# Earlier prefetch and hi/lo split of the output-projection weights, and the modulation-row broadcast moved to the first output phase

A Trainium2 kernel in raw Bass, reviewed for correctness before it was run.

## The reference

~~~python
import jax, jax.numpy as jnp
from jax import lax
import numpy as np
D_MODEL = 1024
BATCH = 1
SEQ = 1024
DEPTH = 1
D_CONV_A = D_MODEL
D_CONV_B = D_MODEL
K_SHORT = 3
K_CONF = 31
D_IN = 3 * D_CONV_A + 2 * D_CONV_B + 2 * D_MODEL
N_GROUPS = 4
EXPERTS_PER_GROUP = 8
N_EXPERTS = N_GROUPS * EXPERTS_PER_GROUP
TOP_K = 2
D_EXPERT = D_MODEL // 2
BLOCK_ROWS = 128
RMS_EPS = 1e-6
LN_EPS = 1e-5
kernel_name = "hybrid_shortconv_conformer_hmoe_block"
def rmsnorm(x, g):
    xf = x.astype(jnp.float32)
    y = xf * lax.rsqrt(jnp.mean(xf * xf, axis=-1, keepdims=True) + RMS_EPS)
    return (y * g.astype(jnp.float32)).astype(x.dtype)
def layernorm(x, g, b):
    xf = x.astype(jnp.float32)
    mu = jnp.mean(xf, axis=-1, keepdims=True)
    var = jnp.mean(jnp.square(xf - mu), axis=-1, keepdims=True)
    y = (xf - mu) * lax.rsqrt(var + LN_EPS)
    return (y * g.astype(jnp.float32) + b.astype(jnp.float32)).astype(x.dtype)
def depthwise_conv(x, w):
    k = w.shape[0]
    pad = k // 2
    return lax.conv_general_dilated(
        x, w[:, None, :].astype(x.dtype), window_strides=(1,), padding=[(pad, pad)],
        dimension_numbers=("NWC", "WIO", "NWC"), feature_group_count=x.shape[-1])
def mixer_sublayer(h, w_in, conv_a, w_a_out, conv_b, b_conv_b, ln_g, ln_b, w_b_out, w_o):
    z = h @ w_in
    cuts = np.cumsum([D_CONV_A, D_CONV_A, D_CONV_A, D_CONV_B, D_CONV_B, D_MODEL]).tolist()
    b_a, c_a, x_a, u_b, v_b, g_a, g_b = jnp.split(z, cuts, axis=-1)
    y_a = (b_a * depthwise_conv(c_a * x_a, conv_a)) @ w_a_out
    u = u_b * jax.nn.sigmoid(v_b)
    u = depthwise_conv(u, conv_b) + b_conv_b
    u = jax.nn.silu(layernorm(u, ln_g, ln_b))
    y_b = u @ w_b_out
    m = jax.nn.sigmoid(g_a) * y_a + jax.nn.sigmoid(g_b) * y_b
    return m @ w_o
def hier_moe(h, w_rg, b_rg, w_re, b_re, w_gate, w_up, w_down):
    bsz, s, d = h.shape
    xt = h.reshape(-1, d)
    n = xt.shape[0]
    lg = (xt @ w_rg).astype(jnp.float32) + b_rg.astype(jnp.float32)
    pg = jax.nn.softmax(lg, axis=-1)
    g_idx = jnp.argmax(lg, axis=-1)
    g_prob = jnp.take_along_axis(pg, g_idx[:, None], axis=-1)
    le = ((xt @ w_re).astype(jnp.float32) + b_re.astype(jnp.float32)).reshape(
        n, N_GROUPS, EXPERTS_PER_GROUP)
    le = jnp.take_along_axis(le, g_idx[:, None, None], axis=1)[:, 0]
    top_l, top_i = lax.top_k(le, TOP_K)
    top_p = jax.nn.softmax(top_l, axis=-1)
    weight = (g_prob * top_p).reshape(-1)
    expert = (g_idx[:, None] * EXPERTS_PER_GROUP + top_i).reshape(-1).astype(jnp.int32)
    token = jnp.repeat(jnp.arange(n, dtype=jnp.int32), TOP_K)
    order = jnp.argsort(expert)
    e_sorted = expert[order]
    t_sorted = token[order]
    w_sorted = weight[order]
    counts = jnp.bincount(expert, length=N_EXPERTS)
    padded = ((counts + BLOCK_ROWS - 1) // BLOCK_ROWS) * BLOCK_ROWS
    start = jnp.cumsum(counts) - counts
    pend = jnp.cumsum(padded)
    pstart = pend - padded
    rank = jnp.arange(n * TOP_K, dtype=jnp.int32) - start[e_sorted]
    dest = pstart[e_sorted] + rank
    n_rows = ((n * TOP_K + BLOCK_ROWS - 1) // BLOCK_ROWS) * BLOCK_ROWS + N_EXPERTS * BLOCK_ROWS
    n_blocks = n_rows // BLOCK_ROWS
    tok_buf = jnp.zeros((n_rows,), jnp.int32).at[dest].set(t_sorted)
    w_buf = jnp.zeros((n_rows,), jnp.float32).at[dest].set(w_sorted)
    blk_e = jnp.minimum(
        jnp.searchsorted(pend, jnp.arange(n_blocks) * BLOCK_ROWS, side="right"),
        N_EXPERTS - 1).astype(jnp.int32)
    xb = xt[tok_buf].reshape(n_blocks, BLOCK_ROWS, d)
    def expert_block(args):
        xblk, e = args
        a = xblk @ w_gate[e]
        u = xblk @ w_up[e]
        return (jax.nn.silu(a) * u) @ w_down[e]
    yb = lax.map(expert_block, (xb, blk_e)).reshape(n_rows, d)
    yb = yb * w_buf[:, None].astype(yb.dtype)
    out = jnp.zeros_like(xt).at[tok_buf].add(yb)
    return out.reshape(bsz, s, d)
def setup_inputs(seed: int = 0) -> dict:
    key = jax.random.key(seed)
    ks = jax.random.split(key, 24)
    D, L = D_MODEL, DEPTH
    def nrm(k, shape, scale):
        return jax.random.normal(k, shape, jnp.float32) * scale
    return {
        "x": nrm(ks[0], (BATCH, SEQ, D), 1.0),
        "c": nrm(ks[1], (BATCH, D), 1.0),
        "w_ada": nrm(ks[2], (L, D, 6 * D), 0.5 * D ** -0.5),
        "b_ada": nrm(ks[3], (L, 6 * D), 0.02),
        "g_norm1": 1.0 + nrm(ks[4], (L, D), 0.05),
        "w_in": nrm(ks[5], (L, D, D_IN), D ** -0.5),
        "conv_a": nrm(ks[6], (L, K_SHORT, D_CONV_A), K_SHORT ** -0.5),
        "w_a_out": nrm(ks[7], (L, D_CONV_A, D), D_CONV_A ** -0.5),
        "conv_b": nrm(ks[8], (L, K_CONF, D_CONV_B), K_CONF ** -0.5),
        "b_conv_b": nrm(ks[9], (L, D_CONV_B), 0.02),
        "ln_conv_g": 1.0 + nrm(ks[10], (L, D_CONV_B), 0.05),
        "ln_conv_b": nrm(ks[11], (L, D_CONV_B), 0.02),
        "w_b_out": nrm(ks[12], (L, D_CONV_B, D), D_CONV_B ** -0.5),
        "w_o": nrm(ks[13], (L, D, D), D ** -0.5),
        "g_norm2": 1.0 + nrm(ks[14], (L, D), 0.05),
        "w_router_g": nrm(ks[15], (L, D, N_GROUPS), D ** -0.5),
        "b_router_g": nrm(ks[16], (L, N_GROUPS), 0.01),
        "w_router_e": nrm(ks[17], (L, D, N_EXPERTS), D ** -0.5),
        "b_router_e": nrm(ks[18], (L, N_EXPERTS), 0.01),
        "w_gate": nrm(ks[19], (L, N_EXPERTS, D, D_EXPERT), D ** -0.5),
        "w_up": nrm(ks[20], (L, N_EXPERTS, D, D_EXPERT), D ** -0.5),
        "w_down": nrm(ks[21], (L, N_EXPERTS, D_EXPERT, D), D_EXPERT ** -0.5),
        "g_final": 1.0 + nrm(ks[22], (D,), 0.05),
    }
def reference(x, c, w_ada, b_ada, g_norm1, w_in, conv_a, w_a_out, conv_b, b_conv_b,
              ln_conv_g, ln_conv_b, w_b_out, w_o, g_norm2, w_router_g, b_router_g,
              w_router_e, b_router_e, w_gate, w_up, w_down, g_final):
    for l in range(DEPTH):
        mod = jax.nn.silu(c) @ w_ada[l] + b_ada[l]
        sh1, sc1, gt1, sh2, sc2, gt2 = jnp.split(mod[:, None, :], 6, axis=-1)
        h = rmsnorm(x, g_norm1[l]) * (1.0 + sc1) + sh1
        x = x + gt1 * mixer_sublayer(h, w_in[l], conv_a[l], w_a_out[l], conv_b[l], b_conv_b[l],
                                     ln_conv_g[l], ln_conv_b[l], w_b_out[l], w_o[l])
        h = rmsnorm(x, g_norm2[l]) * (1.0 + sc2) + sh2
        x = x + gt2 * hier_moe(h, w_router_g[l], b_router_g[l], w_router_e[l], b_router_e[l],
                               w_gate[l], w_up[l], w_down[l])
    return rmsnorm(x, g_final)
_drawn_inputs = setup_inputs
def setup_inputs(seed=0):
    import zlib
    import numpy as np
    out = dict(_drawn_inputs(seed))
    spreads = {}
    factors = {'b_conv_b': 8.0,
     'ln_conv_g': 6.513,
     'ln_conv_b': 8.0,
     'g_norm2': 3.245,
     'b_router_g': 8.0,
     'b_router_e': 6.962}
    for name, (base, spread) in spreads.items():
        noise = np.random.default_rng([zlib.crc32(name.encode()), seed]).standard_normal(out[name].shape)
        drawn = base * np.exp(spread * noise) if base else spread * noise
        out[name] = __import__('jax').numpy.asarray(drawn.astype(out[name].dtype))
    for name, factor in factors.items():
        out[name] = (out[name] * factor).astype(out[name].dtype)
    return out
~~~

## The kernel before

This version passed the check below.

Parts that the change does not touch are left out, as marked.

~~~python
from contextlib import ExitStack
import numpy as np
import concourse.bass as bass
from concourse import mybir
F32 = mybir.dt.float32
F32R = mybir.dt.float32r
I32 = mybir.dt.int32
ALU = mybir.AluOpType
ACT = mybir.ActivationFunctionType
AX_X = mybir.AxisListType.X
P = 128
RMS_EPS = 1e-6
LN_EPS = 1e-5
NEG = -3.0e38
KINDS = ["conf_gate", "conf_value", "short_c", "short_x", "short_b", "gate_a", "gate_b"]
W_IN_GROUP = {"short_b": 0, "short_c": 1, "short_x": 2, "conf_value": 3, "conf_gate": 4, "gate_a": 5, "gate_b": 6}
NK = len(KINDS)
W_SLOT = [0, 1, 2, 0, 1, 2, 1]
W_TURN = [0, 0, 0, 1, 1, 1, 2]
W_BACK = [4, 2, 4, 3, 3, 3, 2]
W_PER_ROUND = [2, 3, 2]
PS_SLOT = [0, 1, 2, 3, 0, 1, 2]
ROW_CONV_A, ROW_BIAS_B, ROW_LN_G, ROW_LN_B, ROW_G1, ROW_SH, ROW_SC, ROW_C = 31, 34, 35, 36, 37, 38, 39, 40
N_ROWS = 41
CREDIT_SLAB = NK
CREDIT_ACT_EVAC = 4
CREDIT_DVE_EVAC = 3
CREDIT_FREE = 1
CREDIT_STORE = 2
CREDIT_Y = 1
CREDIT_HID = 1
def slab_turn(n):
    j = n - 8 * NK
    slot = j % 3
    before = [8 * NK - 4, 8 * NK - 1, 8 * NK - 2][j] if j < 3 else n - 3
    return slot, 8 * W_PER_ROUND[slot] + j // 3, before
def encoder_block(nc, x, c, w_ada, b_ada, g_norm1, w_in, conv_a, w_a_out, conv_b, b_conv_b, ln_g, ln_b,
                  w_b_out, w_o, g_norm2, w_rg, b_rg, w_re, b_re, w_gate, w_up, w_down, g_final, out):
    S, D = x.shape
    KT = D // P
    NT = S // P
    H = S // 2
    KB, KA = conv_b.shape[0], conv_a.shape[0]
    PAD_B, PAD_A = KB // 2, KA // 2
    NG = w_rg.shape[1]
    NE = w_re.shape[1]
    EPG = NE // NG
    F = w_gate.shape[2]
    FT = F // P
    PAIRS = 2 * S
    NBLK = PAIRS // P + NE
    NR = NG + NE
    assert D == S == 1024 and KT == 8 and NT == 8 and F == 512 and NBLK % 2 == 0
    with ExitStack() as ctx:
# ... lines 55 to 78 left out
        ln_sw0 = at("ln_sw0", oBl + 6 * T4, [P, S], F32)
        c_sb = at("c_sb", oBl + T4, [P, S], F32)
        cx = at("cx", oBl + 2 * T4, [P, S + 2 * PAD_A], F32)
        conv_acc_a = at("conv_acc_a", oBl + 3 * T4 + 32, [P, S], F32)
        conv_acc_b = at("conv_acc_b", oBl + 4 * T4 + 32, [P, S], F32)
        gate_st = at("gate_st", oBl + 5 * T4 + 32, [P, 2, S], F32)
        w_raw = at("w_raw", oW, [P, 3, KT * P], F32)
        w_hi = at("w_hi", oW + 3 * T4, [P, 3, KT * P], F32R)
        w_lo = at("w_lo", oW + 6 * T4, [P, 3, KT * P], F32R)
        stream = at("stream", oS, [P, 4, D], F32)
        rows = at("rows", oR, [P, 4, D], F32)
        GT1, SH2, A2, GT2 = range(4)
        top = [oM]
        def small(name, shape, dtype=F32):
            n = int(np.prod(shape[1:])) * 4
            t = at(name, top[0], shape, dtype)
            top[0] += (n + 31) // 32 * 32
            return t
        glu_w = S + 2 * PAD_B
        glu = small("glu", [P, glu_w])
# ... lines 99 to 167 left out
        NCH = 6
# ... lines 169 to 184 left out
        ps = ctx.enter_context(nc.psum_tensor("ps", [P, 4, S], F32))
        def dram(name, shape, dtype=F32):
            return nc.dram_tensor(name, shape, dtype, kind="Internal").ap()
# ... lines 188 to 192 left out
        def sem(name):
            return ctx.enter_context(nc.semaphore(name))
# ... lines 195 to 204 left out
        s_ssq, s_rstd, s_xn, s_xT, s_xTev = sem("ssq"), sem("rstd_x"), sem("xn_ready"), sem("xT_ps"), sem("xnT_ready")
        s_macc, s_modc, s_h, s_hhi, s_hlo = sem("macc1_ready"), sem("modc_ps"), sem("h_f32"), sem("h_hi"), sem("h_lo")
        sp_a, sp_g = sem("short_spilled"), [sem("gate_a_spilled"), sem("gate_b_spilled")]
        s_ahi, s_alo = sem("short_hi"), sem("short_lo")
        s_conf, s_mean, s_cent, s_sq, s_var = sem("conf_ready"), sem("mean_ps"), sem("centred"), sem("squared"), sem("var_ps")
        s_ln, s_lsig, s_sw, s_bhi, s_blo = sem("ln_t"), sem("ln_sig"), sem("swish"), sem("conf_hi"), sem("conf_lo")
        ev2 = sem("evac_out")
        s_ma, sp_ma = sem("ma_ready"), sem("ma_spilled")
        s_m, s_mhi, s_mlo = sem("m_f32"), sem("m_hi"), sem("m_lo")
        s_bc, s_bcev, s_bcdv = sem("rows_ps"), sem("rows_act"), sem("rows_dve")
        s_ohi, s_olo = sem("wo_hi"), sem("wo_lo")
        pe_o, s_x1, s_ss3, s_h2 = sem("pe_o"), sem("x1_ready"), sem("ssq3"), sem("h2_ready")
        sp_x1, sp_h2, s_h2T, s_h2Tc, s_lg, s_lgev = (sem("x1_spilled"), sem("h2_spilled"), sem("h2T_ps"), sem("h2T_sb"),
                                                     sem("logits_ps"), sem("logits_sb"))
        s_exp, s_mask, s_rank, s_tab, s_pos = sem("exp_ready"), sem("mask_ready"), sem("rank_ps"), sem("tab_ready"), sem("pos_ready")
        s_e = sem("exp_in")
        s_nb, s_start, s_pend, s_cmp, s_tabp = sem("blocks_ready"), sem("starts_ps"), sem("ends_ps"), sem("ends_cmp"), sem("tab_ps")
        s_ohr, s_inv = sem("one_hot_rows"), sem("inverse_ps")
        e_full = [sem(f"expert_full{i}") for i in range(NCH)]
        gu_hi, gu_lo, gu_used = sem("gu_hi"), sem("gu_lo"), sem("gu_used")
        d_hi, d_lo, d_used = sem("down_hi"), sem("down_lo"), sem("down_used")
# ... lines 226 to 240 left out
        block = ctx.enter_context(nc.Block())
        LN_STEPS = {4: [0, 1], 5: [2, 3, 4], 6: [5, 6, 7]}
        M_ADA1 = 0
        M_ADA2 = M_ADA1 + 2 * KT
        M_A = M_ADA2 + 4 * KT
        M_GA = M_A + KT
        M_GB = M_GA + KT
        M_G2 = M_GB + 2 * KT
        M_WO = M_G2 + 1
        M_XR = M_WO + KT
        def tile(m):
            return stream[:, m % 4, :]
        def load_tile(sp, m, src):
            if m >= 4:
                sp.wait_ge(st_free[m % 4], m // 4)
            sp.dma_start(tile(m), src).then_inc(st_full[m % 4], 16)
        def wait_tile(eng, m):
            eng.wait_ge(st_full[m % 4], 16 * (m // 4 + 1))
        def slab_in(kind, ch):
            col = W_IN_GROUP[kind] * D
            return w_in[:, bass.ds(ch * P + col, P)].rearrange("(k p) n -> p k n", p=P)
        def slab_out(n):
            j = n - NK * KT
            w = w_a_out if j < KT else w_b_out
            return w[:, j % KT * P:(j % KT + 1) * P].rearrange("(k p) n -> p k n", p=P)
        raw3 = w_raw[:].rearrange("p s (k n) -> p s k n", k=KT)
        @block.sync
        def _(sp):
            def held(s, value):
                sp.wait_ge(s, value)
                sp.sem_inc(sp_step, 1)
            for src, r, n in ((conv_b, 0, KB), (conv_a, ROW_CONV_A, KA), (b_conv_b, ROW_BIAS_B, 1), (ln_g, ROW_LN_G, 1),
                              (ln_b, ROW_LN_B, 1), (g_norm1, ROW_G1, 1), (b_ada[0:2], ROW_SH, 2), (c, ROW_C, 1)):
                sp.dma_start(prow[r:r + n, :], src).then_inc(s_par, 16)
            for i in range(NT):
                sp.dma_start(xn[:, i, :], x[i * P:(i + 1) * P, :]).then_inc(x_full[i], 16)
                for q in range(2):
                    load_tile(sp, M_ADA1 + 2 * i + q, w_ada[i * P:(i + 1) * P, q * D:(q + 1) * D])
            sp.wait_ge(s_const, 1)
            sp.dma_start(rows[0:1, :, :], b_ada[2:6].unsqueeze(0)).then_inc(s_rows_in, 16)
            sp.wait_ge(s_cols, 2)
            with sp.Fori(0, KT) as ch:
                for kind in range(NK):
                    s = W_SLOT[kind]
                    held(w_lo_done, ch * NK + (kind - W_BACK[kind] + 1 + CREDIT_SLAB))
                    sp.dma_start(raw3[:, s], slab_in(KINDS[kind], ch)).then_inc(wr_full[s], 16)
                    if kind in (0, 2, 4, 5):
                        q = (0, 2, 4, 5).index(kind)
                        held(st_free[q], ch + M_ADA2 // 4)
                        sp.dma_start(stream[:, q, :], w_ada[bass.ds(ch * P, P), (2 + q) * D:(3 + q) * D]).then_inc(st_full[q], 16)
            def load_slab(n):
                slot, _, before = slab_turn(n)
                sp.wait_ge(w_lo_done, before + 1 + CREDIT_SLAB)
                sp.dma_start(raw3[:, slot], slab_out(n)).then_inc(wr_full[slot], 16)
            n0 = NK * KT
            for n in range(n0, n0 + 3):
# ... lines 297 to 300 left out
            for j in range(KT):
                sp.wait_ge(sp_g[0], 16 * (j + 1))
                load_tile(sp, M_GA + j, d_g[0][j * P:(j + 1) * P, :])
                load_slab(n0 + 3 + j)
            for j in range(KT):
                sp.wait_ge(sp_g[1], 16 * (j + 1))
                load_tile(sp, M_GB + 2 * j, d_g[1][j * P:(j + 1) * P, :])
                sp.wait_ge(sp_ma, 16 * (j + 1))
                load_tile(sp, M_GB + 2 * j + 1, d_ma[j * P:(j + 1) * P, :])
                if j < KT - 3:
                    load_slab(n0 + KT + 3 + j)
            load_tile(sp, M_G2, g_norm2.partition_broadcast(P).rearrange("p a n -> p (a n)"))
            for k in range(KT):
                load_tile(sp, M_WO + k, w_o[k * P:(k + 1) * P, :])
            for i in range(NT):
                load_tile(sp, M_XR + i, x[i * P:(i + 1) * P, :])
                if i == 0:
                    sp.wait_ge(pe_slab, n0 + 2 * KT + CREDIT_SLAB)
                    sp.dma_start(w_r[:, :, 0:NG], w_rg.rearrange("(k p) n -> p k n", p=P)).then_inc(s_wr_in, 16)
                    sp.dma_start(w_r[:, :, NG:NR], w_re.rearrange("(k p) n -> p k n", p=P)).then_inc(s_wr_in, 16)
                    sp.dma_start(b_r[:, 0:NG], b_rg.partition_broadcast(P).rearrange("p a n -> p (a n)")).then_inc(s_wr_in, 16)
                    sp.dma_start(b_r[:, NG:NR], b_re.partition_broadcast(P).rearrange("p a n -> p (a n)")).then_inc(s_wr_in, 16)
            def load_gu(q, e):
# ... lines 324 to 359 left out
            for i in range(NT):
                sp.dma_start(f_x[i // 4][:, i % 4, :], d_x1[i * P:(i + 1) * P, :]).then_inc(x_full[i], 16)
                if i == 0:
                    sp.dma_start(rows[:, SH2, :], g_final.partition_broadcast(P).rearrange("p a n -> p (a n)")).then_inc(s_g2_in, 16)
            for i in range(NT):
                sp.wait_ge(f_out, i + 1)
# ... lines 366 to 369 left out
        def _(pool):
# ... lines 371 to 382 left out
            step(g.affine_select(out=ident[:], in_=ident[:], compare_op=ALU.not_equal, fill=1.0, base=0,
                                 pattern=[[-1, P]], channel_multiplier=1))
            g.memset(rows[:], 0.0).then_inc(s_const, 1)
            pool.wait_ge(s_const, 1)
            pool.wait_ge(s_a1, 1)
# ... lines 388 to 411 left out
            g.tensor_copy(conf_sum[:], running).then_inc(s_csum, 1)
            channel(KT - 1)
            for j in range(KT):
                pool.wait_ge(s_ma, j + 1)
                pool.dma_start(d_ma[j * P:(j + 1) * P, :], tile(M_GA + j)).then_inc(sp_ma, 16)
                pool.wait_ge(sp_ma, 16 * (j + 1))
                pool.sem_inc(st_free[(M_GA + j) % 4], 1)
            pool.wait_ge(pe_slab, NK * KT + 2 * KT + CREDIT_SLAB)
            pool.wait_ge(w_lo_done, NK * KT + 2 * KT + CREDIT_SLAB)
            step(g.affine_select(out=tri[:], in_=ones[:], compare_op=ALU.is_gt, fill=0.0, base=0,
                                 pattern=[[1, P]], channel_multiplier=-1))
            g.iota(iota_g[:], pattern=[[0, NT], [1, NG]], base=0, channel_multiplier=0, allow_small_or_imprecise_dtypes=True)
            g.iota(iota_e[:], pattern=[[0, NT], [1, EPG]], base=0, channel_multiplier=0, allow_small_or_imprecise_dtypes=True)
            g.iota(thr[:], pattern=[[P, NT]], base=0, channel_multiplier=0, allow_small_or_imprecise_dtypes=True)
            step(g.affine_select(out=tri_i[:], in_=ones[:], compare_op=ALU.is_ge, fill=0.0, base=0,
                                 pattern=[[1, P]], channel_multiplier=-1))
            g.iota(iota_r[:], pattern=[[1, P]], base=0, channel_multiplier=0, allow_small_or_imprecise_dtypes=True)
            g.iota(tok1[:], pattern=[[P, NT]], base=1, channel_multiplier=1, allow_small_or_imprecise_dtypes=True)
            g.iota(blk_no[:], pattern=[[1, NBLK]], base=0, channel_multiplier=0, allow_small_or_imprecise_dtypes=True)
            step(g.memset(cum[:, 0, :], 0.0))
            pool.sem_inc(s_const, 1)
            for i in range(NT):
                pool.wait_ge(s_x1, i + 1)
                pool.dma_start(d_x1[i * P:(i + 1) * P, :], tile(M_XR + i)).then_inc(sp_x1, 16)
                pool.wait_ge(s_h2, i + 1)
                pool.dma_start(d_h2[i * P:(i + 1) * P, :], h2[:, i % 2, :]).then_inc(sp_h2, 16)
# ... lines 438 to 484 left out
        def _(act):
# ... lines 486 to 498 left out
            for q in range(2):
                act.sem_inc(g_free[q], CREDIT_FREE)
            def split(n, slot, full, before):
                act.wait_ge(wr_full[slot], full)
                act.wait_ge(pe_slab, before)
                a.copy(w_hi[:, slot, :], w_raw[:, slot, :]).then_inc(w_hi_done, 1)
            act.wait_ge(s_cols, 2)
            for kind in range(2):
# ... lines 507 to 510 left out
            def channel(ch, last):
                for kind in range(NK):
# ... lines 513 to 515 left out
                    if name == "conf_gate":
                        act.wait_ge(dve_evac, ch * 3 + (1 - 3 + CREDIT_DVE_EVAC))
                        act.wait_ge(pe_slab, n_done)
                        a.activation(sig_v[:], src, ACT.Sigmoid).then_inc(act_evac, 1)
                    if name == "short_c":
                        act.wait_ge(dve_evac, ch * 3 + (2 - 3 + CREDIT_DVE_EVAC))
                        act.wait_ge(pe_slab, n_done)
                        a.copy(c_sb[:], src).then_inc(act_evac, 1)
                    if last and kind == NK - 1:
                        for k in range(KT):
# ... lines 526 to 528 left out
                            else:
                                act.wait_ge(pe_slab, n_done)
                            a.copy(A_hi[:, k, :], tile(M_A + k)).then_inc(s_ahi, 1)
                    if name in ("gate_a", "gate_b"):
                        q = 0 if name == "gate_a" else 1
                        act.wait_ge(g_free[q], ch + CREDIT_FREE)
                        act.wait_ge(pe_slab, n_done)
                        a.activation(gate_st[:, q, :], src, ACT.Sigmoid).then_inc(act_evac, 1)
                    k2, over = (kind + 2) % NK, (kind + 2) // NK
# ... lines 538 to 548 left out
            def swish_in(k):
# ... lines 550 to 552 left out
                if k >= 2:
                    act.wait_ge(s_sw, k - 1)
                a.activation((ln_sig1 if k % 2 else s1)[:], u, ACT.Sigmoid, scale=g_col, bias=b_col).then_inc(s_lsig, 1)
                act.wait_ge(s_lsig, 2 * k + 1)
                a.activation(u, u, ACT.Identity, scale=g_col, bias=b_col).then_inc(s_lsig, 1)
            def conf_hi(k):
                act.wait_ge(s_sw, k + 1)
                a.copy(B_hi[:, k, :], (s2 if k % 2 else ln_sw0)[:]).then_inc(s_bhi, 1)
            for j in range(KT):
                split2(n0 + j + 2)
                if j == 1:
                    for spilled in (sp_a, sp_g[0], sp_g[1]):
                        act.wait_ge(spilled, 16 * KT)
                    for k in range(KT):
                        act.wait_ge(s_cent, k + 1)
                        a.activation(conf_sq[:, k, :], conf[:, k * S:(k + 1) * S], ACT.Square).then_inc(s_sq, 1)
                if j == 3:
                    act.wait_ge(s_lnv, 1)
                    a.activation(s1[:], ps[:, 3, :], ACT.Sqrt).then_inc(s_lnr, 1)
                for k in LN_STEPS.get(j, []):
                    swish_in(k)
                    if k >= 1:
                        conf_hi(k - 1)
            conf_hi(KT - 1)
            for j in range(KT):
                act.wait_ge(s_m, j + 1)
                a.copy(A_hi[:, j, :], s2[:]).then_inc(s_mhi, 1)
                split2(n0 + KT + j + 2)
                if j == 1:
                    for q, slot in ((GT1, 2), (SH2, 3)):
                        act.wait_ge(s_bc, q + 1)
                        a.copy(rows[:, q, :], ps[:, slot, :]).then_inc(s_bcev, 1)
                if j == 3:
                    act.wait_ge(s_bc, 4)
                    a.copy(rows[:, GT2, :], ps[:, 3, :]).then_inc(s_bcev, 1)
            for k in range(KT):
                wait_tile(act, M_WO + k)
                act.wait_ge(pe_slab, n0 + 2 * KT + CREDIT_SLAB)
                a.copy(B_hi[:, k, :], tile(M_WO + k)).then_inc(s_ohi, 1)
            def h2_copy(i):
                act.wait_ge(s_h2T, i + 1)
                if i >= 1:
                    act.wait_ge(s_lg, i)
                a.copy(s2[:], ps[:, 2, :]).then_inc(s_h2Tc, 1)
            for i in range(NT):
                act.wait_ge(s_x1, i + 1)
                a.activation(junk3[:], tile(M_XR + i), ACT.Square, accum_out=ss[:, i:i + 1]).then_inc(s_ss3, 1)
                take_root(1, i)
                if i >= 1:
# ... lines 602 to 607 left out
            a.activation(act_warm[:], ident[:, 0:1], ACT.Sigmoid).then_inc(s_warm, 1)
            def gu_split(q, full, before):
                act.wait_ge(e_full[q], full)
                if before is not None:
                    act.wait_ge(gu_used, before)
                a.copy(e_hi[:, q, :], e_raw[:, q, :]).then_inc(gu_hi, 1)
            def d_split(q, full, before):
                act.wait_ge(e_full[4 + q], full)
                if before is not None:
                    act.wait_ge(d_used, before)
                a.copy(e_hi[:, 4 + q, :], e_raw[:, 4 + q, :]).then_inc(d_hi, 1)
            def x_hi(slot, value):
                act.wait_ge(t_done, value)
                a.copy(xT_hi[:, slot, :], ps[:, 2, :]).then_inc(xThi, 1)
            def h_hi(value):
                act.wait_ge(ht_ps, value)
                a.copy(hT_hi[:].rearrange("p f n -> p (f n)"), ps[:, 3, 0:F]).then_inc(ht_hi, 1)
            def gate(par, value, before):
                act.wait_ge(gu_used, value)
                if before is not None:
                    act.wait_ge(a_h, before)
                a.activation(sg[:], ps[:, par, 0:F], ACT.Sigmoid).then_inc(sgd, 1)
            for q in range(4):
# ... lines 631 to 660 left out
        def _(dve):
# ... lines 662 to 679 left out
            def split(slot, n_hi):
                dve.wait_ge(w_hi_done, n_hi)
                v.tensor_tensor(w_lo[:, slot, :], w_raw[:, slot, :], w_hi[:, slot, :].bitcast(F32), ALU.subtract).then_inc(w_lo_done, 1)
            def rms(stage, i):
                n = stage * NT + i + 1
# ... lines 685 to 729 left out
            for k in range(KT):
# ... lines 731 to 734 left out
                dve.wait_ge(s_hhi, k + 1)
                v.tensor_tensor(A_lo[:, k, :], hsc[:, k % 2, :], A_hi[:, k, :].bitcast(F32), ALU.subtract).then_inc(s_hlo, 1)
                if k % 2 == 0 and k + 2 < KT:
                    h_even(k + 2)
            dve.wait_ge(s_rows_in, 16)
            TAPS = {1: range(0, 5), 2: range(5, 11), 3: range(11, 15), 4: range(15, 21), 5: range(21, 26), 6: range(26, KB)}
            LAST_TAPS = {1: range(0, 5), 2: range(5, 11), 3: range(11, 15), 6: range(15, KB)}
            N_STEPS = 1 + 4 + KB - 1 + KA
            def channel(ch, last):
# ... lines 744 to 748 left out
                for kind in range(NK):
# ... lines 750 to 754 left out
                    if name == "conf_value":
                        dve.wait_ge(act_evac, ch * 4 + (1 + CREDIT_ACT_EVAC))
                        dve.wait_ge(pe_slab, n_done)
                        v.tensor_tensor(glu[:, PAD_B:PAD_B + S], src, sig_v[:], ALU.mult).then_inc(dve_evac, 1)
                        dve.wait_ge(dve_evac, ch * 3 + (1 + CREDIT_DVE_EVAC))
                    if name == "short_x":
                        dve.wait_ge(act_evac, ch * 4 + (2 + CREDIT_ACT_EVAC))
                        dve.wait_ge(pe_slab, n_done)
                        v.tensor_tensor(cx[:, PAD_A:PAD_A + S], src, c_sb[:], ALU.mult).then_inc(dve_evac, 1)
                        dve.wait_ge(dve_evac, ch * 3 + (2 + CREDIT_DVE_EVAC))
# ... lines 765 to 771 left out
                    if name == "short_b":
                        dve.wait_ge(pe_slab, n_done)
                        v.tensor_tensor(conv_acc_a[:], src, conv_acc_a[:], ALU.mult).then_inc(dve_evac, 1)
                    k2 = (kind + 2) % NK
# ... lines 776 to 783 left out
                    if last and kind == NK - 1:
                        for k in range(KT):
                            dve.wait_ge(s_ahi, k + 1)
                            v.tensor_tensor(A_lo[:, k, :], tile(M_A + k), A_hi[:, k, :].bitcast(F32), ALU.subtract).then_inc(s_alo, 1)
                            dve.wait_ge(s_alo, k + 1)
                            dve.sem_inc(st_free[(M_A + k) % 4], 1)
# ... lines 790 to 823 left out
            def conf_lo(k):
                dve.wait_ge(s_bhi, k + 1)
                v.tensor_tensor(B_lo[:, k, :], (s2 if k % 2 else ln_sw0)[:], B_hi[:, k, :].bitcast(F32), ALU.subtract).then_inc(s_blo, 1)
            def add_squares(k, other, ready, n):
                dve.wait_ge(s_sq, ready)
# ... lines 829 to 831 left out
            for j in range(KT):
                dve.wait_ge(pe_slab, n0 + j + 1 + CREDIT_SLAB)
                wait_tile(dve, M_GA + j)
                v.tensor_tensor(tile(M_GA + j), ps[:, j % 2, :], tile(M_GA + j), ALU.mult).then_inc(s_ma, 1)
                split2(n0 + j + 2)
                if j == 1:
# ... lines 838 to 856 left out
                    step(v.tensor_tensor(s2[:], s1[:], s1[:], ALU.mult))
                    step(v.scalar_tensor_tensor(s2[:], s2[:], -0.5, ps[:, 3, :], ALU.mult, ALU.mult))
                    step(v.scalar_tensor_tensor(ps[:, 3, :], s2[:], 1.5, s1[:], ALU.add, ALU.mult))
                    ln_t(0)
                    ln_t(1)
                for k in LN_STEPS.get(j, []):
                    swish(k)
                if j == 6:
                    conf_lo(KT - 1)
            for j in range(KT):
                mg, mm = M_GB + 2 * j, M_GB + 2 * j + 1
                dve.wait_ge(pe_slab, n0 + KT + j + 1 + CREDIT_SLAB)
                wait_tile(dve, mg)
                step(v.tensor_tensor(s1[:], ps[:, j % 2, :], tile(mg), ALU.mult))
                dve.sem_inc(ev2, 1)
                dve.sem_inc(st_free[mg % 4], 1)
                wait_tile(dve, mm)
                if j >= 1:
                    dve.wait_ge(s_mlo, j)
                else:
                    dve.wait_ge(s_blo, KT)
                v.tensor_tensor(s2[:], s1[:], tile(mm), ALU.add).then_inc(s_m, 1)
                dve.wait_ge(s_m, j + 1)
                dve.sem_inc(st_free[mm % 4], 1)
                dve.wait_ge(s_mhi, j + 1)
                v.tensor_tensor(A_lo[:, j, :], s2[:], A_hi[:, j, :].bitcast(F32), ALU.subtract).then_inc(s_mlo, 1)
                split2(n0 + KT + j + 2)
                if j == 3:
                    dve.wait_ge(s_bc, A2 + 1)
                    step(v.tensor_copy(rows[:, A2, :], ps[:, 2, :]))
                    dve.sem_inc(s_bcdv, 1)
            wait_tile(dve, M_G2)
            step(v.scalar_tensor_tensor(rows[:, A2, :], rows[:, A2, :], 1.0, tile(M_G2), ALU.add, ALU.mult))
            dve.sem_inc(st_free[M_G2 % 4], 1)
            for k in range(KT):
                dve.wait_ge(s_ohi, k + 1)
                v.tensor_tensor(B_lo[:, k, :], tile(M_WO + k), B_hi[:, k, :].bitcast(F32), ALU.subtract).then_inc(s_olo, 1)
                dve.wait_ge(s_olo, k + 1)
                dve.sem_inc(st_free[(M_WO + k) % 4], 1)
            dve.wait_ge(s_bcev, 3)
            def logits_evac(i):
                dve.wait_ge(s_lg, i + 1)
                dve.wait_ge(s_wr_in, 64)
                v.tensor_tensor(logits[:, i, :], ps[:, 3, 0:NR], b_r[:], ALU.add).then_inc(s_lgev, 1)
            for i in range(NT):
                xt = tile(M_XR + i)
                dve.wait_ge(pe_o, i + 1)
                step(v.tensor_tensor(s1[:], ps[:, i % 2, :], rows[:, GT1, :], ALU.mult))
                dve.sem_inc(ev2, 1)
                wait_tile(dve, M_XR + i)
                v.tensor_tensor(xt, s1[:], xt, ALU.add).then_inc(s_x1, 1)
                if i >= 2:
# ... lines 909 to 915 left out
                step(v.scalar_tensor_tensor(hh, xt, rstd[:, i:i + 1], rows[:, A2, :], ALU.mult, ALU.mult))
                v.tensor_tensor(hh, hh, rows[:, SH2, :], ALU.add).then_inc(s_h2, 1)
            logits_evac(NT - 2)
            logits_evac(NT - 1)
# ... lines 920 to 923 left out
            FAR = 1.0e3
# ... lines 925 to 1003 left out
            def gu_split(q, value):
                dve.wait_ge(gu_hi, value)
                v.tensor_tensor(e_lo[:, q, :], e_raw[:, q, :], e_hi[:, q, :].bitcast(F32), ALU.subtract).then_inc(gu_lo, 1)
            def d_split(q, value):
                dve.wait_ge(d_hi, value)
                v.tensor_tensor(e_lo[:, 4 + q, :], e_raw[:, 4 + q, :], e_hi[:, 4 + q, :].bitcast(F32), ALU.subtract).then_inc(d_lo, 1)
            def x_lo(slot, value):
                dve.wait_ge(xThi, value)
                v.tensor_tensor(xT_lo[:, slot, :], ps[:, 2, :], xT_hi[:, slot, :].bitcast(F32), ALU.subtract).then_inc(xTlo, 1)
            def hidden(par, n):
                dve.wait_ge(sgd, n)
# ... lines 1015 to 1017 left out
            def h_lo(value):
                dve.wait_ge(ht_hi, value)
                v.tensor_tensor(hT_lo[:].rearrange("p f n -> p (f n)"), ps[:, 3, 0:F],
                                hT_hi[:].rearrange("p f n -> p (f n)").bitcast(F32), ALU.subtract).then_inc(ht_lo, 1)
            def y_out(dst, blk, used):
                dve.wait_ge(d_used, used)
                v.scalar_tensor_tensor(dst, ps[:, 3, :], w_all[:, bass.ds(blk, 1)], rows[:, GT2, :], ALU.mult, ALU.mult).then_inc(y_ev, 1)
            n_blk = dve.value_load(tab[0:1, NBLK:NBLK + 1], min_val=PAIRS // P, max_val=NBLK - 1)
            for q in range(2):
# ... lines 1027 to 1063 left out
        def _(pe):
# ... lines 1065 to 1101 left out
            PS_FREE = {
# ... lines 1103 to 1105 left out
            def channel(ch, last):
                for kind in range(NK):
                    s, per, off = PS_FREE[kind]
                    pe.wait_ge(s, ch * per + off)
                    pe.wait_ge(w_lo_done, ch * NK + (kind + 1 + CREDIT_SLAB))
                    slab_product(W_SLOT[kind], ps[:, PS_SLOT[kind], :], s_hlo if kind == 0 else None,
                                 s_lastk if last and kind == NK - 1 else None).then_inc(pe_slab, 1)
            with pe.Fori(0, KT - 1) as ch:
                channel(ch, False)
            channel(KT - 1, True)
            n0 = NK * KT
            def statistic(dst, parts, done):
                for n, part in enumerate(parts):
                    for h in range(2):
                        last = t.matmul(dst[:, h * H:(h + 1) * H], mean_w[:], part[:, h * H:(h + 1) * H],
                                        start=(n == 0), stop=(n == len(parts) - 1))
                last.then_inc(done, 1)
            def mean():
                pe.wait_ge(act_evac, CREDIT_ACT_EVAC + 4 * KT)
                pe.wait_ge(s_csum, KT + 1)
                pe.wait_ge(s_conf, KT)
                statistic(ps[:, 2, :], [conf_sum[:], conf[:, (KT - 1) * S:KT * S]], s_mean)
            def variance():
                pe.wait_ge(s_sqs, 6)
                statistic(ps[:, 3, :], [conf_sq[:, 0, :], conf_sq[:, 4, :]], s_var)
            pe.wait_ge(dve_evac, CREDIT_DVE_EVAC + 3 * KT)
            for j in range(KT):
                slot, _, _ = slab_turn(n0 + j)
                pe.wait_ge(w_lo_done, n0 + j + 1 + CREDIT_SLAB)
                if j == 1:
                    pe.wait_ge(act_evac, CREDIT_ACT_EVAC + 4 * KT - 1)
                if j >= 2:
                    pe.wait_ge(s_ma, j - 1)
                slab_product(slot, ps[:, j % 2, :], s_alo if j == 0 else None, None, (5, variance) if j == 3 else None).then_inc(pe_slab, 1)
                if j == 1:
                    mean()
            def rows_sum(q, slot):
                for h in range(2):
                    last = t.matmul(ps[:, slot, h * H:(h + 1) * H], ones[:], rows[:, q, h * H:(h + 1) * H], start=True, stop=True)
                last.then_inc(s_bc, 1)
            for j in range(KT):
                slot, _, _ = slab_turn(n0 + KT + j)
                pe.wait_ge(w_lo_done, n0 + KT + j + 1 + CREDIT_SLAB)
                if j < 2:
                    pe.wait_ge(s_ma, KT - 1 + j)
                else:
                    pe.wait_ge(ev2, j - 1)
                for k in range(KT):
                    if j == 0:
                        pe.wait_ge(s_blo, k + 1)
                    for h in range(2):
                        ch_ = slice(h * H, (h + 1) * H)
                        last = three(ps[:, j % 2, ch_], w_hi[:, slot, k * P:(k + 1) * P], w_lo[:, slot, k * P:(k + 1) * P],
                                     B_hi[:, k, ch_], B_lo[:, k, ch_], k == 0, k == KT - 1)
                last.then_inc(pe_slab, 1)
                if j == 1:
                    rows_sum(GT1, 2)
                    rows_sum(SH2, 3)
                if j == 3:
                    pe.wait_ge(s_bcev, 2)
                    rows_sum(A2, 2)
                    rows_sum(GT2, 3)
            def h2_transpose(i):
                pe.wait_ge(s_h2, i + 1)
                if i == 0:
                    pe.wait_ge(s_bcdv, 1)
                else:
                    pe.wait_ge(s_h2Tc, i)
                for k in range(KT):
                    last = t.transpose(ps[:, 2, k * P:(k + 1) * P], h2[:, i % 2, k * P:(k + 1) * P], ident[:])
                last.then_inc(s_h2T, 1)
            def router(i):
                pe.wait_ge(s_h2Tc, i + 1)
                pe.wait_ge(s_wr_in, 64)
                if i == 0:
                    pe.wait_ge(s_bcev, 3)
                else:
                    pe.wait_ge(s_lgev, i)
                for k in range(KT):
                    last = t.matmul(ps[:, 3, 0:NR], s2[:, k * P:(k + 1) * P], w_r[:, k, :], start=(k == 0), stop=(k == KT - 1))
                last.then_inc(s_lg, 1)
            pe.wait_ge(s_mlo, KT)
            for i in range(NT):
                pe.wait_ge(ev2, KT - 1 + i)
                for k in range(KT):
                    if i == 0:
                        pe.wait_ge(s_olo, k + 1)
                    for h in range(2):
                        ch_ = slice(h * H, (h + 1) * H)
                        last = three(ps[:, i % 2, ch_], A_hi[:, k, i * P:(i + 1) * P], A_lo[:, k, i * P:(i + 1) * P],
                                     B_hi[:, k, ch_], B_lo[:, k, ch_], k == 0, k == KT - 1)
                last.then_inc(pe_o, 1)
                if i >= 2:
                    router(i - 2)
                if i >= 1:
                    h2_transpose(i - 1)
            router(NT - 2)
# ... lines 1203 to 1207 left out
            t.matmul(ps[:, 0, 0:NT * NE], ones[:], cum[:, 0:NT, :].rearrange("p i e -> p (i e)"), start=False, stop=True)
            t.matmul(ps[0:NE, 1, 0:1], cum[:, NT, :], ones[:, 0:1], start=True, stop=True).then_inc(s_rank, 1)
            pe.wait_ge(s_nb, 1)
            t.matmul(ps[:, 3, 0:NE], nb_b[:], tri[0:NE, 0:NE], start=True, stop=True).then_inc(s_start, 1)
            t.matmul(ps[0:NE, 3, H:H + 1], tri_i[0:NE, 0:NE], nb_e[:], start=True, stop=True).then_inc(s_pend, 1)
            def inverse(k):
                pe.wait_ge(s_ohr, k + 1)
# ... lines 1215 to 1219 left out
            pe.wait_ge(s_cmp, 1)
            t.matmul(ps[0:1, 1, H:H + NBLK + 1], ones[0:NE, 0:1], cmp_b[:], start=True, stop=True).then_inc(s_tabp, 1)
            inverse(1).then_inc(s_inv, 1)
            pe.wait_ge(s_pos, 1)
# ... lines 1224 to 1283 left out
_INS = ["x", "c", "w_ada", "b_ada", "g_norm1", "w_in", "conv_a", "w_a_out", "conv_b", "b_conv_b", "ln_conv_g", "ln_conv_b",
        "w_b_out", "w_o", "g_norm2", "w_router_g", "b_router_g", "w_router_e", "b_router_e", "w_gate", "w_up", "w_down", "g_final"]
def kernel(**inputs):
# ... lines 1287 to 1290 left out
    for name in _INS:
# ... lines 1292 to 1299 left out
        args.append(nc.dram_tensor(f"in_{name}_dram", a.shape, mybir.dt.from_np(a.dtype), kind="ExternalInput").ap())
    S, D = arrays["in_x_dram"].shape
    args.append(nc.dram_tensor("out_0_dram", (S, D), F32, kind="ExternalOutput").ap())
# ... lines 1303 to 1306 left out
~~~

## The change

The change removes a serial stretch between the second group of output slabs and the `w_o` product. Row blocks of `w_o` are prefetched into weight-slab memory as it falls free: three into `w_raw`, four into retired `w_hi`/`w_lo` slots, and one into the stream ring. They are split into `B_hi`/`B_lo` block by block behind the last slab, paced by a new semaphore `s_bk`. The partition sums that broadcast GT1, SH2, A2 and GT2 move into `mean()`, where PSUM slots 2 and 3 are idle, so the later transposes and router need fewer waits.

~~~diff
--- before.py
+++ after.py
@@ -84,8 +84,9 @@
         gate_st = at("gate_st", oBl + 5 * T4 + 32, [P, 2, S], F32)
         w_raw = at("w_raw", oW, [P, 3, KT * P], F32)
         w_hi = at("w_hi", oW + 3 * T4, [P, 3, KT * P], F32R)
         w_lo = at("w_lo", oW + 6 * T4, [P, 3, KT * P], F32R)
+        wo_buf = [at(f"wo_raw{i}", oW + o * T4, [P, D], F32) for i, o in enumerate((4, 7, 5, 8))]
         stream = at("stream", oS, [P, 4, D], F32)
         rows = at("rows", oR, [P, 4, D], F32)
         GT1, SH2, A2, GT2 = range(4)
         top = [oM]
@@ -210,10 +211,11 @@
         s_ln, s_lsig, s_sw, s_bhi, s_blo = sem("ln_t"), sem("ln_sig"), sem("swish"), sem("conf_hi"), sem("conf_lo")
         ev2 = sem("evac_out")
         s_ma, sp_ma = sem("ma_ready"), sem("ma_spilled")
         s_m, s_mhi, s_mlo = sem("m_f32"), sem("m_hi"), sem("m_lo")
-        s_bc, s_bcev, s_bcdv = sem("rows_ps"), sem("rows_act"), sem("rows_dve")
+        s_bc, s_bcev = sem("rows_ps"), sem("rows_act")
         s_ohi, s_olo = sem("wo_hi"), sem("wo_lo")
+        s_bk, wo_full = sem("last_out_slab_k"), [sem(f"wo_full{i}") for i in range(4)]
         pe_o, s_x1, s_ss3, s_h2 = sem("pe_o"), sem("x1_ready"), sem("ssq3"), sem("h2_ready")
         sp_x1, sp_h2, s_h2T, s_h2Tc, s_lg, s_lgev = (sem("x1_spilled"), sem("h2_spilled"), sem("h2T_ps"), sem("h2T_sb"),
                                                      sem("logits_ps"), sem("logits_sb"))
         s_exp, s_mask, s_rank, s_tab, s_pos = sem("exp_ready"), sem("mask_ready"), sem("rank_ps"), sem("tab_ready"), sem("pos_ready")
@@ -246,9 +248,9 @@
         M_GA = M_A + KT
         M_GB = M_GA + KT
         M_G2 = M_GB + 2 * KT
         M_WO = M_G2 + 1
-        M_XR = M_WO + KT
+        M_XR = M_WO + 1
         def tile(m):
             return stream[:, m % 4, :]
         def load_tile(sp, m, src):
             if m >= 4:
@@ -263,8 +265,21 @@
             j = n - NK * KT
             w = w_a_out if j < KT else w_b_out
             return w[:, j % KT * P:(j % KT + 1) * P].rearrange("(k p) n -> p k n", p=P)
         raw3 = w_raw[:].rearrange("p s (k n) -> p s k n", k=KT)
+        WO_SLAB = NK * KT + 2 * KT
+        def wo_raw(k):
+            if k < 3:
+                return w_raw[:, slab_turn(WO_SLAB + k)[0], :]
+            return wo_buf[k - 3][:] if k < KT - 1 else tile(M_WO)
+        def wait_wo(eng, k):
+            if k < 3:
+                slot, turn, _ = slab_turn(WO_SLAB + k)
+                eng.wait_ge(wr_full[slot], 16 * (turn + 1))
+            elif k < KT - 1:
+                eng.wait_ge(wo_full[k - 3], 16)
+            else:
+                wait_tile(eng, M_WO)
         @block.sync
         def _(sp):
             def held(s, value):
                 sp.wait_ge(s, value)
@@ -308,11 +323,18 @@
                 sp.wait_ge(sp_ma, 16 * (j + 1))
                 load_tile(sp, M_GB + 2 * j + 1, d_ma[j * P:(j + 1) * P, :])
                 if j < KT - 3:
                     load_slab(n0 + KT + 3 + j)
+                else:
+                    k = j - (KT - 3)
+                    slot, _, before = slab_turn(WO_SLAB + k)
+                    sp.wait_ge(w_lo_done, before + 1 + CREDIT_SLAB)
+                    sp.dma_start(wo_raw(k), w_o[k * P:(k + 1) * P, :]).then_inc(wr_full[slot], 16)
+            for k in range(3, KT - 1):
+                sp.wait_ge(pe_slab, WO_SLAB - 3 + (k - 3) // 2 + 1 + CREDIT_SLAB)
+                sp.dma_start(wo_raw(k), w_o[k * P:(k + 1) * P, :]).then_inc(wo_full[k - 3], 16)
             load_tile(sp, M_G2, g_norm2.partition_broadcast(P).rearrange("p a n -> p (a n)"))
-            for k in range(KT):
-                load_tile(sp, M_WO + k, w_o[k * P:(k + 1) * P, :])
+            load_tile(sp, M_WO, w_o[(KT - 1) * P:KT * P, :])
             for i in range(NT):
                 load_tile(sp, M_XR + i, x[i * P:(i + 1) * P, :])
                 if i == 0:
                     sp.wait_ge(pe_slab, n0 + 2 * KT + CREDIT_SLAB)
@@ -417,8 +439,9 @@
                 pool.wait_ge(sp_ma, 16 * (j + 1))
                 pool.sem_inc(st_free[(M_GA + j) % 4], 1)
             pool.wait_ge(pe_slab, NK * KT + 2 * KT + CREDIT_SLAB)
             pool.wait_ge(w_lo_done, NK * KT + 2 * KT + CREDIT_SLAB)
+            pool.wait_ge(s_olo, KT)
             step(g.affine_select(out=tri[:], in_=ones[:], compare_op=ALU.is_gt, fill=0.0, base=0,
                                  pattern=[[1, P]], channel_multiplier=-1))
             g.iota(iota_g[:], pattern=[[0, NT], [1, NG]], base=0, channel_multiplier=0, allow_small_or_imprecise_dtypes=True)
             g.iota(iota_e[:], pattern=[[0, NT], [1, EPG]], base=0, channel_multiplier=0, allow_small_or_imprecise_dtypes=True)
@@ -560,8 +583,11 @@
                 a.copy(B_hi[:, k, :], (s2 if k % 2 else ln_sw0)[:]).then_inc(s_bhi, 1)
             for j in range(KT):
                 split2(n0 + j + 2)
                 if j == 1:
+                    for q in (GT1, SH2, A2, GT2):
+                        act.wait_ge(s_bc, q + 1)
+                        a.copy(rows[:, q, :], ps[:, 2 + q % 2, :]).then_inc(s_bcev, 1)
                     for spilled in (sp_a, sp_g[0], sp_g[1]):
                         act.wait_ge(spilled, 16 * KT)
                     for k in range(KT):
                         act.wait_ge(s_cent, k + 1)
@@ -573,23 +599,23 @@
                     swish_in(k)
                     if k >= 1:
                         conf_hi(k - 1)
             conf_hi(KT - 1)
+            def wo_hi(k):
+                wait_wo(act, k)
+                if k < KT - 1:
+                    act.wait_ge(s_bk, k + 1)
+                else:
+                    act.wait_ge(pe_slab, WO_SLAB + CREDIT_SLAB)
+                a.copy(B_hi[:, k, :], wo_raw(k)).then_inc(s_ohi, 1)
             for j in range(KT):
+                if j == KT - 1:
+                    for k in range(KT - 1):
+                        wo_hi(k)
                 act.wait_ge(s_m, j + 1)
                 a.copy(A_hi[:, j, :], s2[:]).then_inc(s_mhi, 1)
                 split2(n0 + KT + j + 2)
-                if j == 1:
-                    for q, slot in ((GT1, 2), (SH2, 3)):
-                        act.wait_ge(s_bc, q + 1)
-                        a.copy(rows[:, q, :], ps[:, slot, :]).then_inc(s_bcev, 1)
-                if j == 3:
-                    act.wait_ge(s_bc, 4)
-                    a.copy(rows[:, GT2, :], ps[:, 3, :]).then_inc(s_bcev, 1)
-            for k in range(KT):
-                wait_tile(act, M_WO + k)
-                act.wait_ge(pe_slab, n0 + 2 * KT + CREDIT_SLAB)
-                a.copy(B_hi[:, k, :], tile(M_WO + k)).then_inc(s_ohi, 1)
+            wo_hi(KT - 1)
             def h2_copy(i):
                 act.wait_ge(s_h2T, i + 1)
                 if i >= 1:
                     act.wait_ge(s_lg, i)
@@ -862,9 +888,20 @@
                 for k in LN_STEPS.get(j, []):
                     swish(k)
                 if j == 6:
                     conf_lo(KT - 1)
+            def wo_lo(k):
+                dve.wait_ge(s_ohi, k + 1)
+                v.tensor_tensor(B_lo[:, k, :], wo_raw(k), B_hi[:, k, :].bitcast(F32), ALU.subtract).then_inc(s_olo, 1)
+                dve.wait_ge(s_olo, k + 1)
             for j in range(KT):
+                if j == KT - 1:
+                    for k in range(KT - 1):
+                        wo_lo(k)
+                    wait_tile(dve, M_G2)
+                    dve.wait_ge(s_bcev, 4)
+                    step(v.scalar_tensor_tensor(rows[:, A2, :], rows[:, A2, :], 1.0, tile(M_G2), ALU.add, ALU.mult))
+                    dve.sem_inc(st_free[M_G2 % 4], 1)
                 mg, mm = M_GB + 2 * j, M_GB + 2 * j + 1
                 dve.wait_ge(pe_slab, n0 + KT + j + 1 + CREDIT_SLAB)
                 wait_tile(dve, mg)
                 step(v.tensor_tensor(s1[:], ps[:, j % 2, :], tile(mg), ALU.mult))
@@ -880,21 +917,10 @@
                 dve.sem_inc(st_free[mm % 4], 1)
                 dve.wait_ge(s_mhi, j + 1)
                 v.tensor_tensor(A_lo[:, j, :], s2[:], A_hi[:, j, :].bitcast(F32), ALU.subtract).then_inc(s_mlo, 1)
                 split2(n0 + KT + j + 2)
-                if j == 3:
-                    dve.wait_ge(s_bc, A2 + 1)
-                    step(v.tensor_copy(rows[:, A2, :], ps[:, 2, :]))
-                    dve.sem_inc(s_bcdv, 1)
-            wait_tile(dve, M_G2)
-            step(v.scalar_tensor_tensor(rows[:, A2, :], rows[:, A2, :], 1.0, tile(M_G2), ALU.add, ALU.mult))
-            dve.sem_inc(st_free[M_G2 % 4], 1)
-            for k in range(KT):
-                dve.wait_ge(s_ohi, k + 1)
-                v.tensor_tensor(B_lo[:, k, :], tile(M_WO + k), B_hi[:, k, :].bitcast(F32), ALU.subtract).then_inc(s_olo, 1)
-                dve.wait_ge(s_olo, k + 1)
-                dve.sem_inc(st_free[(M_WO + k) % 4], 1)
-            dve.wait_ge(s_bcev, 3)
+            wo_lo(KT - 1)
+            dve.sem_inc(st_free[M_WO % 4], 1)
             def logits_evac(i):
                 dve.wait_ge(s_lg, i + 1)
                 dve.wait_ge(s_wr_in, 64)
                 v.tensor_tensor(logits[:, i, :], ps[:, 3, 0:NR], b_r[:], ALU.add).then_inc(s_lgev, 1)
@@ -1119,15 +1145,25 @@
                     for h in range(2):
                         last = t.matmul(dst[:, h * H:(h + 1) * H], mean_w[:], part[:, h * H:(h + 1) * H],
                                         start=(n == 0), stop=(n == len(parts) - 1))
                 last.then_inc(done, 1)
+            def rows_sum(q, slot):
+                for h in range(2):
+                    last = t.matmul(ps[:, slot, h * H:(h + 1) * H], ones[:], rows[:, q, h * H:(h + 1) * H], start=True, stop=True)
+                last.then_inc(s_bc, 1)
             def mean():
                 pe.wait_ge(act_evac, CREDIT_ACT_EVAC + 4 * KT)
+                for q in (GT1, SH2, A2, GT2):
+                    if q >= 2:
+                        pe.wait_ge(s_bcev, q - 1)
+                    rows_sum(q, 2 + q % 2)
+                pe.wait_ge(s_bcev, 3)
                 pe.wait_ge(s_csum, KT + 1)
                 pe.wait_ge(s_conf, KT)
                 statistic(ps[:, 2, :], [conf_sum[:], conf[:, (KT - 1) * S:KT * S]], s_mean)
             def variance():
                 pe.wait_ge(s_sqs, 6)
+                pe.wait_ge(s_bcev, 4)
                 statistic(ps[:, 3, :], [conf_sq[:, 0, :], conf_sq[:, 4, :]], s_var)
             pe.wait_ge(dve_evac, CREDIT_DVE_EVAC + 3 * KT)
             for j in range(KT):
                 slot, _, _ = slab_turn(n0 + j)
@@ -1138,12 +1174,8 @@
                     pe.wait_ge(s_ma, j - 1)
                 slab_product(slot, ps[:, j % 2, :], s_alo if j == 0 else None, None, (5, variance) if j == 3 else None).then_inc(pe_slab, 1)
                 if j == 1:
                     mean()
-            def rows_sum(q, slot):
-                for h in range(2):
-                    last = t.matmul(ps[:, slot, h * H:(h + 1) * H], ones[:], rows[:, q, h * H:(h + 1) * H], start=True, stop=True)
-                last.then_inc(s_bc, 1)
             for j in range(KT):
                 slot, _, _ = slab_turn(n0 + KT + j)
                 pe.wait_ge(w_lo_done, n0 + KT + j + 1 + CREDIT_SLAB)
                 if j < 2:
@@ -1156,41 +1188,32 @@
                     for h in range(2):
                         ch_ = slice(h * H, (h + 1) * H)
                         last = three(ps[:, j % 2, ch_], w_hi[:, slot, k * P:(k + 1) * P], w_lo[:, slot, k * P:(k + 1) * P],
                                      B_hi[:, k, ch_], B_lo[:, k, ch_], k == 0, k == KT - 1)
+                    if j == KT - 1 and k < KT - 1:
+                        last.then_inc(s_bk, 1)
                 last.then_inc(pe_slab, 1)
-                if j == 1:
-                    rows_sum(GT1, 2)
-                    rows_sum(SH2, 3)
-                if j == 3:
-                    pe.wait_ge(s_bcev, 2)
-                    rows_sum(A2, 2)
-                    rows_sum(GT2, 3)
             def h2_transpose(i):
                 pe.wait_ge(s_h2, i + 1)
-                if i == 0:
-                    pe.wait_ge(s_bcdv, 1)
-                else:
+                if i >= 1:
                     pe.wait_ge(s_h2Tc, i)
                 for k in range(KT):
                     last = t.transpose(ps[:, 2, k * P:(k + 1) * P], h2[:, i % 2, k * P:(k + 1) * P], ident[:])
                 last.then_inc(s_h2T, 1)
             def router(i):
                 pe.wait_ge(s_h2Tc, i + 1)
                 pe.wait_ge(s_wr_in, 64)
-                if i == 0:
-                    pe.wait_ge(s_bcev, 3)
-                else:
+                if i >= 1:
                     pe.wait_ge(s_lgev, i)
                 for k in range(KT):
                     last = t.matmul(ps[:, 3, 0:NR], s2[:, k * P:(k + 1) * P], w_r[:, k, :], start=(k == 0), stop=(k == KT - 1))
                 last.then_inc(s_lg, 1)
-            pe.wait_ge(s_mlo, KT)
             for i in range(NT):
                 pe.wait_ge(ev2, KT - 1 + i)
                 for k in range(KT):
                     if i == 0:
                         pe.wait_ge(s_olo, k + 1)
+                        pe.wait_ge(s_mlo, k + 1)
                     for h in range(2):
                         ch_ = slice(h * H, (h + 1) * H)
                         last = three(ps[:, i % 2, ch_], A_hi[:, k, i * P:(i + 1) * P], A_lo[:, k, i * P:(i + 1) * P],
                                      B_hi[:, k, ch_], B_lo[:, k, ch_], k == 0, k == KT - 1)
~~~

## The check

The check is the build for the chip, then a run in the instruction-level simulator with its race detector on. The run must end, and the outputs must be finite and agree with the reference within bounds. The ways it can end:

A. it passes
B. a data race: two accesses to the same memory (SBUF, PSUM or DRAM) that nothing orders, a PSUM bank conflict among them
C. a semaphore race: a wait that different increments can meet, or an increment or clear that is not ordered with a wait and can change what the wait sees
D. deadlock or hang: instructions wait on each other for ever, whether the build finds the cycle, the simulator stops, or the run times out
E. NaN or inf turns up in an output or on the way
F. wrong values: finite, but they differ from the reference by more than the check allows
G. a read of memory that was never written or still holds another tile's data, or an access out of bounds
H. the build refuses the kernel: no space, an operand or instruction that the hardware rules do not allow, or a check of the builder such as low-precision accumulation
I. the chip stops the program with an error

## The review, before the run

Numbers used: `NK*KT` = 56, the output slabs are 56..71, `WO_SLAB` = 72, and credit is 7.

**w_raw reuse (k=0..2).** `slab_turn(72..74)` gives slots 1, 2, 0 with `before` = 69, 70, 71. SP waits `w_lo_done >= before + 1 + CREDIT_SLAB`, which is 77, 78, 79. By then both readers of the old raw slab are done. Turns are 29, 21 and 22, one past the last slab load in each slot (24+5, 16+5 and 16+6 earlier loads). `wait_wo` therefore waits for the right load.

**wo_buf over w_hi/w_lo.** Offsets 4 and 7 are slot 1 (slab 69). Offsets 5 and 8 are slot 2 (slab 70). The `pe_slab` wait is 77 for k=3,4 and 78 for k=5,6, which is exactly "slab 69 done" and "slab 70 done". Slab 71 runs from slot 0, offsets 3 and 6, which no `wo_buf` overwrites. The last real `split2` is slab 71 at j=5, before ACT and DVE reach their j=7 blocks.

**B_hi/B_lo overwrite.** PE increments `s_bk` on the last matmul of each k<7 of slab 71 and `pe_slab` on k=7, so each matmul carries one increment. `wo_hi(k)` waits `s_bk >= k+1`, or `pe_slab` 79 for k=7. `wo_lo(k)` follows through `s_ohi`. PE's first row block waits `s_olo` and `s_mlo` per k, which replaces the blanket `s_mlo` wait.

**Deadlock around j=7.** PE slab 71 needs `ev2 >= 6` (DVE j=5) and `w_lo_done` 79 (DVE j=5). Neither depends on the new DVE block. `M_G2` (tile 80) and `M_WO` (81) need tiles 76 and 77, freed at DVE j=6. SP issues both before `M_XR`. ACT reaches `wo_hi(0)` after `s_m` 7, from DVE j=6. No cycle.

**Stream ring.** `M_XR` = 82. M_XR+0 needs tile 78 freed, M_XR+2 needs `M_G2`, and M_XR+3 needs `M_WO`; each is freed once. Accesses go through `tile` and `m % 4`, so the shift by seven is consistent.

**Later tenants of the weight area.** Pool gained `pool.wait_ge(s_olo, KT)`. SP's `w_r`/`b_r` loads did not, and this looked the most dangerous. However, they follow `load_tile(M_XR)`, which waits `st_free[2] >= 20`. The 20th increment is tile 78, released by DVE at j=7 after `wo_lo(0..6)` has completed. Blocks 0..6 have been read by then, and block 7 lives in `stream`. Expert loads come later still.

**Rows moved into mean().** Slot 2's last reader is gate_b, covered by `act_evac` 36. Slot 3's is short_x, covered by `dve_evac` 27. GT1 and SH2 go to slots 2 and 3. A2 waits `s_bcev >= 1`, GT2 waits 2, the mean waits 3, and the variance waits 4. ACT copies in the same order from `2 + q % 2`. ACT gets there after `split2(n0+3)`, which needs only slab 56 from PE, so the exchange cannot lock. Slots 0 and 1, which DVE evacuates, are other banks.

**Are the rows final that early?** The `M_A` tiles have all loaded only after every `M_ADA2` tile is freed. `A_lo` comes from `M_A`, and PE consumed all of `s_alo` in slab 56. The accumulation must therefore precede `mean()`. This assumes the unseen release follows the accumulation's completion.

**Dropped waits.** `h2_transpose(0)` and `router(0)` lose their explicit PSUM guards. `s_h2` and `s_h2Tc` come after every earlier DVE and ACT use of slots 2 and 3. DVE waits `s_bcev` 4 before it touches A2 and before the GT1, SH2 and GT2 reads.

**Shapes, dtypes, numerics.** Each buffer is [128, 1024] F32. `B_hi` is still rounded by an ACT copy to F32R. The arithmetic is unchanged. Four more semaphores net should fit.

**Least trust.** The ordering of `w_r` through `st_free`, and the early read of `rows` and `ones`, both lean partly on lines that are left out.

Chances: A 86%, B 6%, C 1%, D 3%, E 0.5%, F 2%, G 0.5%, H 1%, I 0%.

Forecast: A.

## The result

The version passed the check. It also gave the right result on a Trainium2 chip.

## Which parts matter

Each of these was run through the same check:

- the change without its part at lines 564 to 591 (from `for spilled in (sp_a, sp_g[0], sp_g[1]):`) of the kernel before: deadlocked ("DeadlockException: Deadlock detected! / simulate(): machine quiescent with 39 timeline(s) still parked — deadlock: /   core 0 I-1308: parked on SemWait { wait: SyncWait { sync_type: semaphore, id: 144, ant_name: Some("centred"), wait_mode: sem_ge_imm, wait_value: Some(1), wait_reg: None }, receive_overhead_ns: 8 }")

## Why

**Rows exchange in `mean()`.** The four sums share two PSUM slots. GT1 and A2 use slot 2, and SH2 and GT2 use slot 3.
- PE waits `s_bcev` at 1 before A2 and at 2 before GT2, so each slot has been copied out before its second sum.
- `pe.wait_ge(s_bcev, 3)` guards slot 2 before the mean, and `pe.wait_ge(s_bcev, 4)` guards slot 3 before the variance.
- ACT answers in the same order with `act.wait_ge(s_bc, q + 1)`.

It also depends on where the ACT copies stand: in the first output loop at `j == 1`, ahead of `act.wait_ge(s_cent, k + 1)`.

The run with the ACT part left out confirms this. ACT then meets the `s_cent` wait first, and its old `rows` copies come only in the second output loop. PE, inside `mean()`, waits for `s_bcev` at 1 before the `statistic` call that raises `s_mean`. The statement that raises `s_cent` is in omitted lines; centring needs the mean, so it must come after `s_mean`. ACT thus waits for the centring, the centring for PE, and PE for a copy further down ACT's own queue. The message, parked on "centred" at value 1, fits. That part also holds `wo_hi`, but the printed wait comes earlier, so the run says nothing about `wo_hi`.

**`w_raw` as landing space.** Slabs 72, 73 and 74 map to slots 1, 2 and 0, with `before` 69, 70 and 71. SP waits `w_lo_done` at 77, 78 and 79. The low-half subtract is the last reader of a raw slab, so each slot is free. `wait_wo` asks for 16 × 30, 16 × 22 and 16 × 23, one load past the last slab in each slot.

**Retired `w_hi`/`w_lo` slots.** The order `(4, 7, 5, 8)` pairs k=3,4 with slot 1 and k=5,6 with slot 2. The `pe_slab` waits are 77 and 78, the ends of slabs 69 and 70. Written as `(4, 5, 7, 8)`, k=4 would land in slot 2 while slab 70 could still be reading it (not run).

**`B_hi`/`B_lo`.** Slab 71 still reads the old contents. `last.then_inc(s_bk, 1)` after each k below 7, matched by `act.wait_ge(s_bk, k + 1)`, lets ACT overwrite only finished blocks; block 7 waits for `pe_slab` at 79. DVE follows through `s_ohi`, and PE's first row block through `s_olo` and `s_mlo`. Without the `s_bk` wait, new weights could replace operands still in use (not run).

**Block 7 last.** `wo_lo(KT - 1)` stands after DVE's loop. ACT runs `wo_hi(KT - 1)` after its own loop, whose last trip waits for `s_m` at 8, and DVE raises that in its last trip. Had DVE's early loop covered all eight blocks, it would have waited for `s_ohi` at 8 before raising that `s_m` (not run).

**Later tenants.** Pool gained `pool.wait_ge(s_olo, KT)`. SP's router loads gained no direct wait. They follow `load_tile(sp, M_XR + i, ...)` for tile 82, which needs `st_free[2]` at 20. The twentieth increment is tile 78, freed by DVE after the `wo_lo` waits for blocks 0 to 6. Block 7 lives in `stream`.

**Not settled.** The addresses of `w_r`, `tri` and their neighbours, the code that accumulates `rows`, and the guard inside `split2` are in omitted lines. Only the passing check and the chip run vouch for those. Apart from the ACT part, no wait was tested by removal.

## On a chip

A simulator pass follows one modelled timing. The Trainium skill (PSUM — Partial Sum Buffer) says that two engines on one bank and quadrant at once raise an error and can spoil data, so the `s_bc`/`s_bcev` handshake on slots 2 and 3 has to hold under real timing as well. The Trainium2 run gave the right result, which answers this for that run; that slots 0 and 1, which DVE evacuates meanwhile, lie in other banks rests on the code.

## The review in hindsight

The forecast of A was right. The deciding steps were the numeric ones: `before` 69, 70, 71 against waits of 77, 78, 79; and the `pe_slab` pairing of the four retired slots.

One argument is right but leaves a point unsaid. On the rows exchange the review says "ACT gets there after `split2(n0+3)`, which needs only slab 56 from PE, so the exchange cannot lock." That covers what comes before the copies on ACT, which is what the conclusion needs, because the changed code puts the copies first in the `j == 1` block. It does not name ACT's `s_cent` wait, which stands after the copies and depends on the mean PE computes after the exchange. The run with the ACT part left out shows that this order matters.

The review marked as an assumption that `rows` is final before `mean()`, and gave the tile-release chain behind it, which was the right weight for something resting on omitted lines.

## What to carry to other kernels

When a handshake between two in-order engines moves earlier on one side, move the other side as well, and place the answering instruction ahead of every wait that depends on what the first engine does afterwards. The run without the ACT part deadlocked with a wait on `centred` parked. When retired buffers take new data, match each new load to the last reader of that exact slot by number, and check that later tenants of the memory wait for the new readers too, directly or through a chain that can be written out.
